# A change to a kernel

A Trainium2 kernel in Tile for eight cores. Each change is traced through the code before it is run; then its result is given, and at the end why.

## The inputs

From the reference program:

~~~python
D_MODEL = 1024
BATCH = 1
SEQ = 256
DEPTH = 1
CHUNK = 64
N_META = 16
CONV_CH = D_MODEL
CONV_WIDTH = 31
FOX_HEADS = 16
FOX_HEAD_DIM = 64
FOX_WIDTH = FOX_HEADS * FOX_HEAD_DIM
Q_BLOCK = 128
N_EXPERTS = 32
TOP_K = 4
D_EXPERT = D_MODEL
SWIGLU_ALPHA = 1.702
SWIGLU_LIMIT = 7.0
MOE_BLOCK = 256
RMS_EPS = 1e-5
LN_EPS = 1e-5
FORGET_BIAS_INIT = 3.0
OFF_GLU = 0
OFF_Q = OFF_GLU + 2 * CONV_CH
OFF_K = OFF_Q + FOX_WIDTH
OFF_V = OFF_K + FOX_WIDTH
OFF_F = OFF_V + FOX_WIDTH
OFF_GA = OFF_F + FOX_HEADS
OFF_GB = OFF_GA + D_MODEL
IN_COLS = OFF_GB + D_MODEL
kernel_name = 'hybrid_conv_fox_moe_streaming_block'
_drawn_inputs = setup_float32
def setup_float32(seed: int = 0) -> dict:
    key = jax.random.key(0)
    ks = jax.random.split(key, 24)
    f32 = jnp.float32
    nrm = lambda k, shape, s: jax.random.normal(k, shape, f32) * s
    b_in = nrm(ks[4], (DEPTH, IN_COLS), 0.02).at[:, OFF_F:OFF_GA].add(FORGET_BIAS_INIT)
    return {
        'x': nrm(ks[0], (BATCH, SEQ, D_MODEL), 1.0),
        'meta_tokens': nrm(ks[1], (N_META, D_MODEL), 1.0),
        'attn_norm_g': 1.0 + nrm(ks[2], (DEPTH, D_MODEL), 0.05),
        'w_in': nrm(ks[3], (DEPTH, D_MODEL, IN_COLS), D_MODEL ** -0.5),
        'b_in': b_in,
        'conv_w': nrm(ks[5], (DEPTH, CONV_WIDTH, CONV_CH), CONV_WIDTH ** -0.5),
        'conv_b': nrm(ks[6], (DEPTH, CONV_CH), 0.02),
        'conv_ln_g': 1.0 + nrm(ks[7], (DEPTH, CONV_CH), 0.05),
        'conv_ln_b': nrm(ks[8], (DEPTH, CONV_CH), 0.02),
        'w_conv_out': nrm(ks[9], (DEPTH, CONV_CH, D_MODEL), CONV_CH ** -0.5),
        'w_attn_out': nrm(ks[10], (DEPTH, FOX_WIDTH, D_MODEL), FOX_WIDTH ** -0.5),
        'w_mix_out': nrm(ks[11], (DEPTH, D_MODEL, D_MODEL), D_MODEL ** -0.5),
        'ffn_norm_g': 1.0 + nrm(ks[12], (DEPTH, D_MODEL), 0.05),
        'router_w': nrm(ks[13], (DEPTH, D_MODEL, N_EXPERTS), D_MODEL ** -0.5),
        'router_b': nrm(ks[14], (DEPTH, N_EXPERTS), 0.01),
        'w_gu': nrm(ks[15], (DEPTH, N_EXPERTS, D_MODEL, 2 * D_EXPERT), D_MODEL ** -0.5),
        'b_gu': nrm(ks[16], (DEPTH, N_EXPERTS, 2 * D_EXPERT), 0.01),
        'w_down': nrm(ks[17], (DEPTH, N_EXPERTS, D_EXPERT, D_MODEL), D_EXPERT ** -0.5),
        'b_down': nrm(ks[18], (DEPTH, N_EXPERTS, D_MODEL), 0.01),
        'final_norm_g': 1.0 + nrm(ks[19], (D_MODEL,), 0.05),
    }
def setup_float32(seed=0):
    import zlib
    import numpy as np
    out = dict(_drawn_inputs(seed))
    spreads = {}
    factors = {'b_gu': 8.0, 'b_down': 8.0}
    for name, (base, spread) in spreads.items():
        noise = np.random.default_rng([zlib.crc32(name.encode()), seed]).standard_normal(out[name].shape)
        drawn = base * np.exp(spread * noise) if base else spread * noise
        out[name] = __import__('jax').numpy.asarray(drawn.astype(out[name].dtype))
    for name, factor in factors.items():
        out[name] = (out[name] * factor).astype(out[name].dtype)
    return out
def setup_inputs():
    return {k: jnp.asarray(v).astype(jnp.bfloat16) for k, v in setup_float32(0).items()}
~~~

## The kernel

This version passes the check below. Parts that the changes do not touch are left out, as marked.

~~~python
import contextlib
import concourse.bass as bass
from concourse import mybir
BF = mybir.dt.bfloat16
F32 = mybir.dt.float32
OP = mybir.AluOpType
AF = mybir.ActivationFunctionType
AXL = mybir.AxisListType
GROUP = [list(range(8))]
AX = ("core_a", "core_b", "hbm")
CAP = 64
NE = 4
def input_shard_spec():
    return {
        "w_gu": (None, AX, None, None),
        "w_down": (None, AX, None, None),
        "b_gu": (None, AX, None),
        "b_down": (None, AX, None),
        "conv_w": (None, None, AX),
        "conv_b": (None, AX),
        "conv_ln_g": (None, AX),
        "conv_ln_b": (None, AX),
# ... lines 23 to 26 left out
def kernel(tc, ins, outs):
# ... lines 28 to 30 left out
    with es:
        const = es.enter_context(tc.tile_pool(name="const", bufs=1))
        wp = es.enter_context(tc.tile_pool(name="wp", bufs=8))
        sp_pid = nc.sync.partition_id()
        gp = nc.gpsimd
        mid = contextlib.ExitStack()
        early = mid.enter_context(tc.tile_pool(name="early", bufs=1))
        xt = early.tile([128, 2, 1024], BF, name="xt")
        mt = early.tile([16, 1024], BF, name="mt")
        wfl = early.tile([128, 16], BF, name="wfl")
        wfall = early.tile([128, 8, 16], BF, name="wfall")
        weights = [[wp.tile([128, 8, 1024], BF, name="wt") for _ in range(3)]]
# ... lines 43 to 47 left out
        rowa = early.tile([39, 128], BF, name="rowa")
        rowb = early.tile([10, 128], BF, name="rowb")
# ... lines 50 to 53 left out
        wf = early.tile([128, 8, 2], BF, name="wf")
        bf2 = early.tile([2, 1], BF, name="bf2")
        wgrp = {}
        chain = []
        DEPTH = 4
        def sload(out, in_, throttle=True):
            d = nc.sync.dma_start(out=out, in_=in_)
            if throttle and len(chain) >= DEPTH:
                tc.add_manual_dep(d.ins, chain[-DEPTH].ins.name, mybir.DependencyInfo(mybir.DependencyClass.Sync, mybir.DependencyReason.DATA), reason="dma depth")
            chain.append(d)
        def wcols(name, off, throttle=True):
            w = early.tile([128, 8, 128], BF, name="w_" + name, tag="wg", bufs=5)
            for hf in range(2):
                sload(w[:, 4 * hf:4 * hf + 4, :], win[:, 4 * hf:4 * hf + 4, bass.ds(sp_pid * 128 + off, 128)], throttle)
            wgrp[name] = w
# ... lines 69 to 77 left out
        wco = const.tile([128, 8, 128], BF, name="wco")
        wao = const.tile([128, 8, 128], BF, name="wao")
        for w, nm in ((wco, "w_conv_out"), (wao, "w_attn_out")):
            sload(w[:], ins[nm][0].rearrange("(p k) c -> p k c", k=8))
        wmix = const.tile([128, 1024], BF, name="wmix")
# ... lines 83 to 86 left out
        xo = const.tile([128, 256], BF, name="xo")
        grow = const.tile([4, 2, 256], BF, name="grow")
        rw = const.tile([128, 8, 32], BF, name="rw")
        rbb = const.tile([32, 32], BF, name="rbb")
        bgg = const.tile([8, NE, 128], BF, name="bgg")
        bgu = const.tile([8, NE, 128], BF, name="bgu")
        bdn = const.tile([NE, 1024], BF, name="bdn")
# ... lines 94 to 100 left out
        def wload(out, in_, throttle):
            sload(out, in_, throttle)
            if smalls and len(chain) % 2:
                o, i = smalls.pop(0)
                nc.sync.dma_start(out=o, in_=i)
# ... lines 106 to 122 left out
        for e in range(NE):
            if e > 0:
                weights.append([wp.tile([128, 8, 1024], BF, name="wt") for _ in range(3)])
            load_expert(e, weights[e], lambda o, i: wload(o, i, e < 3), 2 if e == 0 else 0)
        warm = const.tile([128, 2], F32, name="warm")
        nc.vector.memset(warm[:], 0.0)
        ident = const.tile([128, 128], BF, name="ident")
        gp.memset(ident[:], 1.0)
        gp.affine_select(out=ident[:], in_=ident[:], pattern=[[-1, 128]], compare_op=OP.is_equal, fill=0.0, base=0, channel_multiplier=1)
        onesf = const.tile([128, 128], F32, name="onesf")
        nc.vector.memset(onesf[:], 1.0)
        mhalf = const.tile([128, 3], F32, name="mhalf")
        nc.vector.memset(mhalf[:], -0.5)
        identf = const.tile([128, 128], F32, name="identf")
        gp.tensor_copy(identf[:], ident[:])
        cmask = const.tile([128, 128], BF, name="cmask")
        gp.memset(cmask[:], 0.0)
        gp.affine_select(out=cmask[:], in_=cmask[:], pattern=[[-1, 128]], compare_op=OP.is_ge, fill=-1.0e30, base=0, channel_multiplier=1)
        dv_pid = nc.vector.partition_id()
        selx = early.tile([128, 2, 32], BF, name="selx")
        gp.memset(selx[:], 0.0)
        selh = early.tile([2, 2, 128], BF, name="selh")
        for h in range(2):
            gp.tensor_copy(selh[:, h, :], ident[0:2, h:h + 1].to_broadcast([2, 128]))
        lnw = const.tile([128, 1], BF, name="lnw")
        gp.memset(lnw[:], 1.0 / 1024)
        ones4 = early.tile([2, 272], F32, name="ones4")
# ... lines 150 to 156 left out
        ps = mid.enter_context(tc.tile_pool(name="ps", bufs=2, space=bass.MemoryType.PSUM))
        BA, BB, BQ, BK, BV, BGA, BGB, CB, LG, LB = range(10)
        ET = mybir.EngineType
        order = tc.manual_schedule(engines={ET.PE, ET.Activation, ET.DVE})
        order.__enter__()
        V, A, T = nc.vector, nc.scalar, nc.tensor
        sqj = early.tile([128, 1024], BF, name="sqj")
        sqk = early.tile([128, 1024], BF, name="sqk", tag="dg")
        ssq = early.tile([128, 4], F32, name="ssq")
        gp.memset(ssq[:], 1.0)
        glu = early.tile([128, 286], BF, name="glu")
        gp.memset(glu[:, 0:14], 0.0)
        A.activation(warm[:, 0:1], warm[:, 1:2], AF.Exp)
        ob16 = onesf[:].bitcast(BF)
        def spin(p, n):
            for _ in range(n):
                T.matmul(p[:, 0:256], ob16[:, 0:128], ob16, start=True, stop=True, skip_group_check=True)
        spin(ps.tile([128, 512], F32, name="acc"), 20)
        pra = ps.tile([128, 39], BF, name="tr")
        T.transpose(pra[:], rowa[:], ident[0:39, 0:39])
        cola = const.tile([128, 8], F32, name="cola")
        V.tensor_copy(cola[:], pra[:, 0:8])
        hcw = early.tile([128, 31], F32, name="hcw")
        V.tensor_scalar(out=hcw[:], in0=pra[:, 8:39], scalar1=0.5, scalar2=None, op0=OP.mult)
        diag = early.tile([128, 31, 128], BF, name="diag")
        def pool_diags(a, b):
            for w in range(a, b):
                gp.tensor_scalar(out=diag[:, w, :], in0=ident[:], scalar1=hcw[:, w:w + 1], scalar2=None, op0=OP.mult)
        pool_diags(0, 6)
        todo = list(range(11, 31))
        def diags(n):
            for _ in range(min(n, len(todo))):
                w = todo.pop(0)
                V.tensor_scalar(out=diag[:, w, :], in0=ident[:], scalar1=hcw[:, w:w + 1], scalar2=None, op0=OP.mult)
        xnT = early.tile([128, 8, 272], BF, name="xnT")
        for k in range(8):
            pt = ps.tile([128, 272], BF, name=("tr", "sc", "mm", "acc")[k % 4])
# ... lines 194 to 199 left out
            else:
                A.mul(xnT[:, k, :], pt[:], cola[:, k:k + 1])
        A.activation(sqj[0:16, :], mt[:], AF.Square, scale=1.0 / 32, accum_out=ssq[0:16, 2:3])
        for t in range(2):
            V.tensor_copy(selx[:, t, 16 * t:16 * t + 16], ident[:, bass.ds(dv_pid * 16, 16)])
        V.scalar_tensor_tensor(out=sqk[:], in0=xt[:, 1, :], scalar=1.0 / 1024, in1=xt[:, 1, :], op0=OP.mult, op1=OP.mult, accum_out=ssq[:, 1:2])
        A.activation(sqj[:, 0:512], xt[:, 0, 0:512], AF.Square, scale=1.0 / 32, accum_out=ssq[:, 0:1])
        V.scalar_tensor_tensor(out=sqk[:, 0:512], in0=xt[:, 0, 512:1024], scalar=1.0 / 1024, in1=xt[:, 0, 512:1024], op0=OP.mult, op1=OP.mult, accum_out=ssq[:, 3:4])
        rst = early.tile([128, 3], F32, name="rst")
        V.tensor_scalar(out=ssq[:, 1:3], in0=ssq[:, 1:3], scalar1=1e-5, scalar2=None, op0=OP.add)
        gp.tensor_tensor(out=rst[:, 1:3], in0=ssq[:, 1:3], in1=mhalf[:, 0:2], op=OP.pow)
        V.tensor_scalar(out=ssq[:, 0:1], in0=ssq[:, 0:1], scalar1=ssq[:, 3:4], scalar2=1e-5, op0=OP.add, op1=OP.add)
        gp.tensor_tensor(out=rst[:, 0:1], in0=ssq[:, 0:1], in1=mhalf[:, 0:1], op=OP.pow)
        for w in range(6, 11):
            A.mul(diag[:, w, :], ident[:], hcw[:, w:w + 1])
        rbc = early.tile([128, 272], F32, name="rbc")
        def mm8(name, lo=0):
            w = wgrp[name]
            p = ps.tile([128, 272], F32, name="mm")
            for k in range(8):
                T.matmul(p[:, 0:272 - lo], w[:, k, :], xnT[:, k, lo:272], start=(k == 0), stop=(k == 7))
            return p
        def scaled(name, p, lo=0):
            o = early.tile([128, 272], F32, name="o_" + name, tag="o", bufs=3)
            V.tensor_tensor(out=o[:, 0:272 - lo], in0=p[:, 0:272 - lo], in1=rbc[:, lo:272], op=OP.mult)
            return o
        pb = mm8("b")
        pa = mm8("a")
        pxo = ps.tile([128, 256], F32, name="sc")
# ... lines 229 to 231 left out
        dgr = early.tile([128, 272], F32, name="dgr")
        diags(2)
        V.tensor_scalar(out=dgr[:, 144:272], in0=ident[:], scalar1=rst[:, 1:2], scalar2=None, op0=OP.mult)
        V.tensor_scalar(out=dgr[0:16, 0:16], in0=ident[0:16, 0:16], scalar1=rst[0:16, 2:3], scalar2=None, op0=OP.mult)
        diags(1)
        V.tensor_scalar(out=dgr[:, 16:144], in0=ident[:], scalar1=rst[:, 0:1], scalar2=None, op0=OP.mult)
        prb = ps.tile([128, 272], F32, name="tr")
        T.matmul(prb[:, 0:16], onesf[0:16, :], dgr[0:16, 0:16], start=True, stop=True)
        T.matmul(prb[:, 16:272], onesf[:], dgr[:, 16:272], start=True, stop=True)
        prow = ps.tile([128, 10], BF, name="tr")
        T.transpose(prow[:], rowb[:], ident[0:10, 0:10])
        V.tensor_copy(wf[:], wfall[:, :, bass.ds(dv_pid * 2, 2)])
        pf = ps.tile([128, 272], F32, name="acc")
# ... lines 245 to 248 left out
        colv = const.tile([128, 10], F32, name="colv")
        V.tensor_copy(colv[:], prow[:])
        half = const.tile([128, 10], F32, name="half")
        V.tensor_scalar(out=half[:], in0=colv[:], scalar1=0.5, scalar2=None, op0=OP.mult)
        ob = scaled("b", pb)
        sgb = early.tile([128, 272], F32, name="sgb")
        A.activation(sgb[:], ob[:], AF.Tanh, bias=half[:, BB:BB + 1], scale=0.5)
        A.copy(xo[:], pxo[:])
        oa = scaled("a", pa)
        V.tensor_scalar(out=oa[:], in0=oa[:], scalar1=colv[:, BA:BA + 1], scalar2=None, op0=OP.add)
        V.scalar_tensor_tensor(out=glu[:, 14:286], in0=sgb[:], scalar=1.0, in1=oa[:], op0=OP.add, op1=OP.mult)
        pc = ps.tile([128, 256], F32, name="acc")
        diags(5)
        bff = early.tile([2, 1], F32, name="bff")
        gp.tensor_copy(bff[:], bf2[:])
        zf = early.tile([2, 272], F32, name="zf")
        V.tensor_tensor(out=zf[:], in0=pf[0:2, :], in1=rbc[0:2, :], op=OP.mult)
        V.tensor_scalar(out=zf[:], in0=zf[:], scalar1=bff[:], scalar2=None, op0=OP.add)
        za = early.tile([2, 272], F32, name="za")
        A.activation(za[:], zf[:], AF.Abs)
# ... lines 269 to 272 left out
        V.tensor_scalar(out=zf[:], in0=zf[:], scalar1=0.0, scalar2=8.0, op0=OP.min, op1=OP.mult)
        A.activation(za[:], za[:], AF.Ln, bias=1.0)
        V.scalar_tensor_tensor(out=za[:], in0=za[:], scalar=8.0, in1=zf[:], op0=OP.mult, op1=OP.subtract)
        cum = zf
        V.tensor_tensor_scan(out=cum[:], data0=ones4[:], data1=za[:], initial=0.0, op0=OP.mult, op1=OP.add)
        ub = early.tile([128, 256], BF, name="ub")
        V.tensor_scalar(out=ub[:], in0=pc[:], scalar1=colv[:, CB:CB + 1], scalar2=None, op0=OP.add)
        usq = early.tile([128, 256], BF, name="usq")
        A.activation(usq[:], pc[:], AF.Square, bias=colv[:, CB:CB + 1])
        u = early.tile([128, 256], F32, name="u")
        A.activation(u[:], pc[:], AF.Identity, bias=colv[:, CB:CB + 1])
        A.activation(warm[:, 0:1], warm[:, 1:2], AF.Exp)
        pk = mm8("k")
        pst = ps.tile([128, 4], F32, name="tr")
# ... lines 287 to 290 left out
        stl = early.tile([128, 4], F32, name="stl")
        V.tensor_copy(stl[:], pst[:])
        stall = const.tile([128, 8, 4], F32, name="stall")
# ... lines 294 to 298 left out
        kT = early.tile([128, 272], BF, name="kT")
        A.activation(kT[:], ok[:], AF.Identity, bias=colv[:, BK:BK + 1])
        pq = mm8("q", lo=16)
        oq = scaled("q", pq, lo=16)
        qT = early.tile([128, 256], BF, name="qT")
        V.tensor_scalar(out=qT[:], in0=oq[:, 0:256], scalar1=colv[:, BQ:BQ + 1], scalar2=None, op0=OP.add)
        chi = early.tile([2, 272], BF, name="chi")
        A.copy(chi[:], cum[:])
        clo = early.tile([2, 272], BF, name="clo")
        V.tensor_tensor(out=clo[:], in0=cum[:], in1=chi[:], op=OP.subtract)
        mx = early.tile([128, 4], F32, name="mx")
        sm = early.tile([128, 4], F32, name="sm")
        pT_A = early.tile([128, 2, 256], BF, name="pT_A")
        pT_M = early.tile([16, 2, 256], BF, name="pT_M")
        pT_B = early.tile([128, 2, 128], BF, name="pT_B")
        sps, prs = [], []
        def scores(i):
            qt, h = i // 2, i % 2
            nk = 144 + 128 * qt
            sp = ps.tile([128, 272], F32, name="sc")
# ... lines 319 to 325 left out
            p = early.tile([128, 272], BF, name="P%d" % i)
            A.activation(p[:, 0:nk], sp[:, 0:nk], AF.Exp, bias=mx[:, i:i + 1], scale=0.125, accum_out=sm[:, i:i + 1])
            prs.append(p)
        def normalise(i):
            nk = 144 + 128 * (i // 2)
            p = prs[i]
            V.reciprocal(sm[:, i:i + 1], sm[:, i:i + 1])
            V.tensor_scalar(out=p[:, 0:nk], in0=p[:, 0:nk], scalar1=sm[:, i:i + 1], scalar2=None, op0=OP.mult)
        scores(0)
        scores(1)
        vt = []
        for i, (lo, n) in enumerate(((0, 16), (16, 128), (144, 128))):
            pv = ps.tile([128, 272], F32, name="mm")
            for k in range(8):
                T.matmul(pv[0:n, 0:128], xnT[:, k, lo:lo + n], wgrp["v"][:, k, :], start=(k == 0), stop=(k == 7))
            v = early.tile([128, 128], BF, name="v%d" % i)
            A.mul(v[0:n, :], pv[0:n, 0:128], rst[0:n, (2, 0, 1)[i]:(2, 0, 1)[i] + 1])
            vt.append(v)
        st = early.tile([128, 4], F32, name="st")
        V.reduce_sum(st[:], stall[:].rearrange("p r s -> p s r"), axis=AXL.X)
        msq = early.tile([128, 2], F32, name="msq")
        V.tensor_tensor(out=msq[:], in0=st[:, 0:2], in1=st[:, 0:2], op=OP.mult)
        V.tensor_tensor(out=msq[:], in0=st[:, 2:4], in1=msq[:], op=OP.subtract)
        rn = early.tile([128, 4], F32, name="rn")
        V.tensor_scalar(out=msq[:], in0=msq[:], scalar1=0.0, scalar2=1e-5, op0=OP.max, op1=OP.add)
        gp.tensor_tensor(out=rn[:, 0:2], in0=msq[:], in1=mhalf[:, 0:2], op=OP.pow)
        normalise(0)
        normalise(1)
        V.scalar_tensor_tensor(out=rn[:, 2:4], in0=st[:, 0:2], scalar=-1.0, in1=rn[:, 0:2], op0=OP.mult, op1=OP.mult)
        dg = early.tile([128, 4, 128], F32, name="dg")
# ... lines 356 to 359 left out
        tA = ps.tile([128, 2, 256], BF, name="tr")
        tM = ps.tile([16, 2, 256], BF, name="tr")
        tB = ps.tile([128, 2, 128], BF, name="mm")
        def ptrans(i):
            qt, h = i // 2, i % 2
            qs = slice(qt * 128, qt * 128 + 128)
            T.transpose(tM[:, h, qs], prs[i][:, 0:16], ident[:])
            T.transpose(tA[:, h, qs], prs[i][:, 16:144], ident[:])
            if qt == 1:
                T.transpose(tB[:, h, :], prs[i][:, 144:272], ident[:])
        ptrans(0)
        ptrans(1)
        plb = ps.tile([128, 2, 256], F32, name="acc")
# ... lines 373 to 375 left out
        V.tensor_tensor(out=u[:], in0=u[:], in1=plb[:, 0, :], op=OP.mult)
        V.tensor_tensor(out=u[:], in0=u[:], in1=plb[:, 1, :], op=OP.add)
        lth = early.tile([128, 256], F32, name="lth", tag="sgb")
        A.activation(lth[:], u[:], AF.Tanh, bias=half[:, LB:LB + 1], scale=half[:, LG:LG + 1])
        z = early.tile([128, 256], F32, name="z")
        V.tensor_scalar(out=z[:], in0=u[:], scalar1=colv[:, LG:LG + 1], scalar2=colv[:, LB:LB + 1], op0=OP.mult, op1=OP.add)
        sl = early.tile([128, 256], BF, name="sl")
        V.scalar_tensor_tensor(out=sl[:], in0=lth[:], scalar=1.0, in1=z[:], op0=OP.add, op1=OP.mult)
        sall = const.tile([128, 8, 256], BF, name="sall")
        aall = const.tile([128, 8, 256], BF, name="aall")
        def agc(dst, src, nm):
            with tc.collective(replica_groups=GROUP, shared_outs=[dst[:]], sems=1, stream=nm) as cc:
                (r,) = cc.sems
                n = cc.remote_dma_broadcast_einops(dst[:], src[:], remote_sem=r, repeat="R (p k) f -> S (R p) k f", sizes={"k": 8})
                cc.wait_inc(r, n, acquire=[dst[:]])
# ... lines 391 to 396 left out
        po = ps.tile([128, 256], F32, name="acc")
# ... lines 398 to 402 left out
        at = early.tile([128, 256], BF, name="at")
        V.tensor_scalar(out=at[:], in0=po[:], scalar1=colv[:, BV:BV + 1], scalar2=None, op0=OP.add)
        agc(aall, at, "a")
        tg = []
        for i, nm in enumerate(("ga", "gb")):
            og = scaled(nm, mm8(nm, lo=16), lo=16)
            g = const.tile([128, 256], F32, name="t" + nm)
            A.activation(g[:], og[:, 0:256], AF.Tanh, bias=half[:, BGA + i:BGA + i + 1], scale=0.5)
            tg.append(g)
        order.__exit__(None, None, None)
        mid.close()
        mid = contextlib.ExitStack()
        late = mid.enter_context(tc.tile_pool(name="late", bufs=1, reuse_waits="tile"))
        ps = mid.enter_context(tc.tile_pool(name="ps2", bufs=1, space=bass.MemoryType.PSUM, reuse_waits="tile"))
        ut = late.tile([128, 128], BF, name="ut")
        gp.memset(ut[:], 1.0)
        gp.affine_select(out=ut[:], in_=ut[:], pattern=[[1, 128]], compare_op=OP.is_gt, fill=0.0, base=0, channel_multiplier=-1)
        ones = late.tile([128, 128], BF, name="ones")
        gp.memset(ones[:], 1.0)
        iota = late.tile([128, CAP], F32, name="iota")
        gp.iota(iota[:], pattern=[[1, CAP]], base=1, channel_multiplier=0, allow_small_or_imprecise_dtypes=True)
        b4 = late.tile([128, 4, 32], F32, name="b4")
        for c in range(1, 4):
            gp.tensor_tensor(out=b4[:, 0, :], in0=(identf[:, 0:32] if c == 1 else b4[:, 0, :]), in1=identf[:, 32 * c:32 * c + 32], op=OP.add)
        gp.tensor_copy(b4[:, 1:4, :], b4[:, 0:1, :].to_broadcast([128, 3, 32]))
        b4f = b4[:].rearrange("p a b -> p (a b)")
        sum32 = late.tile([128, 2, 32], BF, name="sum32")
        gp.memset(sum32[:], 0.0)
        for t in range(2):
            gp.tensor_tensor(out=sum32[:, t, 16 * t:16 * t + 16], in0=b4[:, 0, 0:16], in1=b4[:, 0, 16:32], op=OP.add)
        rwf = late.tile([128, 8, 32], F32, name="rwf")
        selr = late.tile([128, 4, 128], BF, name="selr", tag="G2")
# ... lines 435 to 437 left out
        selc = late.tile([4, 128], BF, name="selc")
        gp.memset(selc[:], 1.0)
        gp.affine_select(out=selc[:], in_=selc[:], pattern=[[1, 128]], compare_op=OP.is_ge, fill=0.0, base=0, channel_multiplier=-32)
        gp.affine_select(out=selc[:], in_=selc[:], pattern=[[-1, 128]], compare_op=OP.is_ge, fill=0.0, base=31, channel_multiplier=32)
        pA = ps.tile([128, 256], F32, name="b0")
        for k in range(8):
            nc.tensor.matmul(pA[:], wco[:, k, :], sall[:, k, :], start=(k == 0), stop=(k == 7))
        m1 = late.tile([128, 256], F32, name="m1", tag="g")
        nc.vector.scalar_tensor_tensor(out=m1[:], in0=tg[0][:], scalar=1.0, in1=pA[:], op0=OP.add, op1=OP.mult)
        pB = ps.tile([128, 256], F32, name="b1")
        for k in range(8):
            nc.tensor.matmul(pB[:], wao[:, k, :], aall[:, k, :], start=(k == 0), stop=(k == 7))
        m2 = late.tile([128, 256], F32, name="m2", tag="uu")
        nc.vector.scalar_tensor_tensor(out=m2[:], in0=tg[1][:], scalar=1.0, in1=pB[:], op0=OP.add, op1=OP.mult)
        mg = late.tile([128, 256], BF, name="mg")
        nc.vector.scalar_tensor_tensor(out=mg[:], in0=m1[:], scalar=0.5, in1=m2[:], op0=OP.mult, op1=OP.add)
        def a2a(dst, srcs, stream):
            with tc.collective(replica_groups=GROUP, shared_outs=[dst[:]], sems=1, stream=stream) as cc:
                (r,) = cc.sems
                n = 0
                for t in range(2):
                    n += cc.remote_dma_broadcast_einops(dst[:, t, :], srcs[t][:], remote_sem=r, rearrange="R (S p) n -> S (R p) n", sizes={"S": 8})
                cc.wait_inc(r, n, acquire=[dst[:]])
        def ag(dst, src, stream):
            with tc.collective(replica_groups=GROUP, shared_outs=[dst], sems=1, stream=stream) as cc:
                (r,) = cc.sems
                n = cc.remote_dma_broadcast_einops(dst, src, remote_sem=r, repeat="R (c t p) n -> S (R p) c t n", sizes={"t": 2, "p": 16})
                cc.wait_inc(r, n, acquire=[dst])
        def gather_sum(p, src):
            for t in range(2):
                for c in range(4):
                    nc.tensor.matmul(p[32 * c:32 * c + 32, :], sum32[:, t, :], src[:, t, c * 256:c * 256 + 256], start=False, stop=(t == 1), tile_position=(0, 32 * c), skip_group_check=True)
        def tok_rstd(src, tag):
            junk = late.tile([128, 256], BF, name="junk")
            sq = late.tile([128, 1], F32, name="sq" + tag)
            nc.scalar.activation(junk[:], src, AF.Square, scale=1.0 / 32, accum_out=sq[:])
            pr = ps.tile([128, 1], F32, name="b3")
            nc.tensor.matmul(pr[:], b4f, sq[:], start=True, stop=True)
            rs = late.tile([128, 1], F32, name="rs" + tag)
            nc.vector.tensor_scalar(out=sq[:], in0=pr[:], scalar1=1e-5, scalar2=None, op0=OP.add)
            gp.tensor_tensor(out=rs[:], in0=sq[:], in1=mhalf[:, 0:1], op=OP.pow)
            return rs
        mixps = []
        for t in range(2):
            mixp = late.tile([128, 1024], BF, name="mixp%d" % t)
            for hh in range(2):
                pm = ps.tile([128, 512], F32, name="b%d" % (4 + 2 * t + hh))
# ... lines 485 to 490 left out
        mixr = late.tile([128, 2, 1024], BF, name="mixr")
        a2a(mixr, mixps, "m")
        fng = late.tile([128, 2, 256], BF, name="fng")
        pfg = ps.tile([128, 2, 256], F32, name="b3")
# ... lines 495 to 497 left out
        for c in range(4):
            prw = ps.tile([128, 2, 32], F32, name="b%d" % (4 + c))
# ... lines 500 to 502 left out
        ph = ps.tile([128, 256], F32, name="b2")
# ... lines 504 to 506 left out
        h2f = late.tile([128, 256], F32, name="h2f")
        nc.vector.tensor_tensor(out=h2f[:], in0=ph[:], in1=fg, op=OP.mult)
        hn = late.tile([128, 256], BF, name="hn")
        nc.vector.tensor_scalar(out=hn[:], in0=h2f[:], scalar1=rs[:], scalar2=None, op0=OP.mult)
        hnall = late.tile([128, 4, 2, 256], BF, name="hnall")
        ag(hnall[:], hn[:], "h")
        h2 = late.tile([128, 256], F32, name="h2")
        nc.scalar.copy(h2[:], ph[:])
        pht = ps.tile([128, 2, 128], F32, name="b0")
        for hh in range(2):
            nc.tensor.transpose(pht[:, hh, :], h2f[:].rearrange("p (n h) -> p h n", h=2)[:, hh, :], identf[:])
        hT = late.tile([128, 2, 4, 32], F32, name="hT")
        nc.vector.tensor_copy(hT[:].rearrange("p a c b -> p (a c b)"), pht[:].rearrange("p a b -> p (a b)"))
        plg = ps.tile([32, 32], F32, name="b1")
# ... lines 521 to 523 left out
        lg = late.tile([32, 32], F32, name="lg")
        nc.vector.scalar_tensor_tensor(out=lg[:], in0=plg[:], scalar=rs[0:32, :], in1=rbb[:], op0=OP.mult, op1=OP.add)
        m8 = late.tile([32, 8], F32, name="m8")
        nc.vector.max(m8[:], lg[:])
        nm = late.tile([32, 1], F32, name="nm")
        nc.vector.tensor_scalar(out=nm[:], in0=m8[:, 0:1], scalar1=-1.0, scalar2=None, op0=OP.mult)
        ex = late.tile([32, 32], F32, name="ex")
        nc.scalar.activation(ex[:], lg[:], AF.Exp, bias=nm[:])
        gs = late.tile([32, 1], F32, name="gs")
        gt = late.tile([32, 32], F32, name="gt")
        nc.vector.scalar_tensor_tensor(out=gt[:], in0=lg[:], scalar=m8[:, 3:4], in1=ex[:], op0=OP.is_ge, op1=OP.mult, accum_out=gs[:])
        nc.vector.reciprocal(gs[:], gs[:])
        nc.vector.tensor_scalar(out=gt[:], in0=gt[:], scalar1=gs[:], scalar2=None, op0=OP.mult)
        gl = late.tile([128, 2, NE], F32, name="gl")
# ... lines 538 to 543 left out
        idle = ps.tile([128, 512], F32, name="b2")
        for _ in range(14):
            T.matmul(idle[:], ones[:], wmix[:, 0:512], start=True, stop=True, skip_group_check=True)
        mk = late.tile([128, 2, NE], BF, name="mk")
        V.tensor_scalar(out=mk[:], in0=gl[:], scalar1=0.0, scalar2=None, op0=OP.is_gt)
        pp = ps.tile([128, 3, NE], F32, name="b1")
# ... lines 550 to 554 left out
        pos = late.tile([128, 2, NE], F32, name="pos")
        V.scalar_tensor_tensor(out=pos[:], in0=pp[:, 0:2, :], scalar=1.0, in1=mk[:], op0=OP.add, op1=OP.mult)
        glb = late.tile([128, 2, NE], BF, name="glb")
        gp.tensor_copy(glb[:], gl[:])
        gh = late.tile([128, 2, NE], F32, name="gh")
        gp.tensor_scalar(out=gh[:], in0=gl[:], scalar1=0.5, scalar2=None, op0=OP.mult)
        def bc(ap, n):
            return ap.unsqueeze(3).to_broadcast([128, 2, n, CAP])
        def one_hot(S, es, eng):
            n = len(es)
            eng.tensor_tensor(out=S[:], in0=iota[:].unsqueeze(1).unsqueeze(1).to_broadcast([128, 2, n, CAP]), in1=bc(pos[:, :, es[0]:es[0] + n], n), op=OP.is_equal)
        def gather(S, n, xe, banks):
            per = 2 if n > 1 else 8
            for kk in range(8 // per):
                pgx = ps.tile([128, per, n * CAP], F32, name=banks[kk])
                for j in range(per):
                    k = kk * per + j
                    for t in range(2):
                        T.matmul(pgx[:, j, :], hnall[:, k // 2, t, (k % 2) * 128:(k % 2) * 128 + 128], S[:, t].rearrange("p e c -> p (e c)"), start=(t == 0), stop=(t == 1))
                if kk % 2 == 0:
                    V.tensor_copy(xe[kk][:], pgx[:])
                else:
                    A.copy(xe[kk][:], pgx[:])
        def combine_matrix(GT, S, es, eng, bank, s0=0):
            n = len(es)
            G2 = late.tile([128, 2, n, 2, CAP], BF, name="G2")
            for d in range(2):
                eng.tensor_tensor(out=G2[:, :, :, d, :], in0=S[:, :, es[0] - s0:es[0] - s0 + n, :], in1=bc(gh[:, :, es[0]:es[0] + n], n), op=OP.mult)
            pgt = ps.tile([2 * CAP, 2, n, 128], BF, name=bank)
            for t in range(2):
                for i in range(n):
                    T.transpose(pgt[:, t, i, :], G2[:, t, i].rearrange("p d c -> p (d c)"), ident[:])
            A.copy(GT[:, :, 0:n, :], pgt[:])
        pbt = ps.tile([128, 2, NE, 8], BF, name="b0")
# ... lines 589 to 591 left out
        bT = late.tile([128, 2, NE, 8], F32, name="bT")
        A.copy(bT[:], pbt[:])
        S = late.tile([128, 2, NE, CAP], BF, name="S")
        one_hot(S, range(NE), V)
        xe = [late.tile([128, 2, NE * CAP], BF, name="xe%d" % kk) for kk in range(4)]
        gather(S, NE, xe, ["b4", "b5", "b6", "b7"])
        mcnt = late.tile([1, 1], F32, name="mcnt")
        V.reduce_max(mcnt[:], pp[0:1, 2, :], axis=AXL.X)
        over = late.tile([1, 1], mybir.dt.int32, name="over")
        V.tensor_scalar(out=over[:], in0=mcnt[:], scalar1=float(CAP), scalar2=None, op0=OP.is_gt)
        def spin_late(p, start):
            T.matmul(p, ones[:], hnall[:].rearrange("p c t n -> p (c t n)")[:, 0:384], start=start, stop=True, skip_group_check=True)
        def up_half(e, w, x, bank):
            p = ps.tile([128, 8, CAP], F32, name=bank)
            for k in range(8):
                for j in range(8):
                    T.matmul(p[:, j, :], w[:, k, j * 128:j * 128 + 128], x(k), start=(k == 0 and j == 0), stop=(k == 7), skip_group_check=True)
            return p
        def biased(p, gu, e, name):
            o = late.tile([128, 8, CAP], BF, name=name)
            V.tensor_tensor(out=o[:], in0=p[:], in1=bT[:, gu, e, :].unsqueeze(2).to_broadcast([128, 8, CAP]), op=OP.add)
            return o
        def act_gate(pg, e):
            g = biased(pg, 0, e, "g")
            V.tensor_scalar(out=g[:], in0=g[:], scalar1=7.0, scalar2=None, op0=OP.min)
            tt = late.tile([128, 8, CAP], BF, name="tt")
            A.activation(tt[:], g[:], AF.Tanh, scale=0.851)
            h = late.tile([128, 8, CAP], BF, name="h", bufs=2)
            V.scalar_tensor_tensor(out=h[:], in0=tt[:], scalar=1.0, in1=g[:], op0=OP.add, op1=OP.mult)
            return h
        def act_up(pu, h, e):
            uu = biased(pu, 1, e, "uu")
            V.tensor_scalar(out=uu[:], in0=uu[:], scalar1=7.0, scalar2=-7.0, op0=OP.min, op1=OP.max)
            act = late.tile([128, 8, CAP], BF, name="act", bufs=3)
            V.scalar_tensor_tensor(out=act[:], in0=uu[:], scalar=1.0, in1=h[:], op0=OP.add, op1=OP.mult)
            return act
        def down(pyc, act, wd, c, ks, last=False):
            for k in ks:
                d = k % 2
                T.matmul(pyc[CAP * d:CAP * d + CAP, :], act[:, k, :], wd[:, 2 * c + k // 4, (k % 4) * 256:(k % 4) * 256 + 256], start=(k < 2), stop=(k >= 6 or (last and k >= 4)), skip_group_check=True)
        CH = (0, 3, 1, 2)
        def down_all(act, wd, tag, banks):
            ys = []
            for hh in range(2):
                py = ps.tile([2 * CAP, 2, 256], F32, name=banks[hh])
                for c in range(2):
                    down(py[:, c, :], act, wd, CH[2 * hh + c], range(8))
                y = late.tile([2 * CAP, 512], BF, name="y%s%d" % (tag, hh))
                A.copy(y[:], py[:].rearrange("p a b -> p (a b)"))
                ys.append(y)
            return ys
        def xs(e):
            return lambda k: xe[k // 2][:, k % 2, e * CAP:e * CAP + CAP]
        def down_pair(act2, wd2, banks):
            ys = []
            for hh in range(2):
                py = ps.tile([2 * CAP, 2, 256], F32, name=banks[hh])
                for c in range(2):
                    for k in range(8):
                        for d in range(2):
                            T.matmul(py[CAP * d:CAP * d + CAP, c, :], act2[d][:, k, :], wd2[d][:, 2 * CH[2 * hh + c] + k // 4, (k % 4) * 256:(k % 4) * 256 + 256], start=(k == 0), stop=(k == 7), skip_group_check=True)
                y = late.tile([2 * CAP, 512], BF, name="yp%d" % hh)
                A.copy(y[:], py[:].rearrange("p a b -> p (a b)"))
                ys.append(y)
            return ys
        GT = late.tile([2 * CAP, 2, 2, 128], BF, name="GT")
        GP = late.tile([2 * CAP, 2, 128], BF, name="GP")
        accs = {}
        def combine(t, GTv, ys):
            for hh in range(2):
                T.matmul(accs[t, hh][:], GTv, ys[hh][:], start=False, stop=False, skip_group_check=True)
        acts = []
        for e in range(2):
            h = act_gate(up_half(e, weights[e][0], xs(e), "b%d" % (2 * e)), e)
            acts.append(act_up(up_half(e, weights[e][1], xs(e), "b%d" % (2 * e + 1)), h, e))
        Gp = late.tile([128, 2, 2, CAP], BF, name="Gp")
        gp.tensor_tensor(out=Gp[:], in0=S[:, :, 0:2, :], in1=bc(gh[:, :, 0:2], 2), op=OP.mult)
        pgp = ps.tile([2 * CAP, 2, 128], BF, name="b7")
        for t in range(2):
            T.transpose(pgp[:, t, :], Gp[:, t].rearrange("p e c -> p (e c)"), ident[:])
        A.copy(GP[:], pgp[:])
        combine_matrix(GT, S, [2, 3], gp, "b6")
        pgl = ps.tile([NE, 2, 128], BF, name="b7")
        for t in range(2):
            T.transpose(pgl[:, t, :], glb[:, t, :], ident[:])
        glT = late.tile([NE, 2, 128], BF, name="glT")
        A.copy(glT[:], pgl[:])
        h = act_gate(up_half(2, weights[2][0], xs(2), "b2"), 2)
        yp = down_pair(acts, [weights[0][2], weights[1][2]], ["b4", "b5"])
        for t in range(2):
            for hh in range(2):
                accs[t, hh] = ps.tile([128, 512], F32, name=("b6", "b7", "b0", "b1")[2 * t + hh])
                for i in range(2):
                    cc = CH[2 * hh + i] * 256
                    T.matmul(accs[t, hh][:, i * 256:i * 256 + 256], glT[:, t, :], bdn[:, cc:cc + 256], start=(i == 0), stop=False, skip_group_check=True)
        act2 = act_up(up_half(2, weights[2][1], xs(2), "b3"), h, 2)
        wx = [wp.tile([128, 8, 1024], BF, name="wt") for _ in range(3)]
        bx = [w[0:1].rearrange("p k c -> p (k c)") for w in (wco, wao)]
        pe = late.tile([128, 2, 1], F32, name="pe")
        ge = late.tile([128, 2, 1], F32, name="ge")
        Sx = late.tile([128, 2, CAP], BF, name="Sx")
        Gx = late.tile([128, 2, CAP], BF, name="Gx")
        GTx = late.tile([CAP, 2, 128], BF, name="GTx")
        xx = late.tile([128, 8, CAP], BF, name="xx")
        ax = late.tile([128, 8, CAP], BF, name="ax")
        gx = late.tile([CAP, 512], BF, name="gx", tag="g")
        tx = late.tile([CAP, 512], BF, name="tx", tag="tt")
        ux = late.tile([CAP, 512], BF, name="ux", tag="uu")
        yx = late.tile([CAP, 1024], BF, name="yx", tag="mixp0")
        bk = [ps.tile([128, 512], F32, name="b%d" % i) for i in (2, 4, 5)]
        flag = nc.values_load(over[0:1, 0:1], min_val=0, max_val=1)
        with tc.If(flag > 0):
            with tc.For_i(0, NE) as e:
                ed = bass.ds(e, 1)
                for i in range(2):
                    nc.sync.dma_start(out=wx[i][:], in_=ins["w_gu"][0, ed, :, i * 1024:i * 1024 + 1024].rearrange("e (k p) c -> p (e k) c", p=128))
                nc.sync.dma_start(out=wx[2][:], in_=ins["w_down"][0, ed].rearrange("e (k p) c -> p (e k) c", p=128))
                for i in range(2):
                    nc.sync.dma_start(out=bx[i], in_=ins["b_gu"][0, ed, i * 1024:i * 1024 + 1024])
                V.tensor_copy(pe[:], pos[:, :, ed])
                V.tensor_copy(ge[:], gh[:, :, ed])
                with tc.For_i(0, 3):
                    V.tensor_scalar(out=pe[:], in0=pe[:], scalar1=-float(CAP), scalar2=None, op0=OP.add)
                    V.tensor_tensor(out=Sx[:], in0=iota[:].unsqueeze(1).to_broadcast([128, 2, CAP]), in1=pe[:].to_broadcast([128, 2, CAP]), op=OP.is_equal)
                    V.tensor_tensor(out=Gx[:], in0=Sx[:], in1=ge[:].to_broadcast([128, 2, CAP]), op=OP.mult)
                    for t in range(2):
                        T.matmul(bk[2][0:CAP, t * 128:t * 128 + 128], Gx[:, t, :], ident[:], start=True, stop=True)
                    A.copy(GTx[:].rearrange("p t n -> p (t n)"), bk[2][0:CAP, 0:256])
                    for k in range(8):
                        for t in range(2):
                            T.matmul(bk[0][:, k * CAP:k * CAP + CAP], hnall[:, k // 2, t, (k % 2) * 128:(k % 2) * 128 + 128], Sx[:, t, :], start=(t == 0), stop=(t == 1))
                    A.copy(xx[:].rearrange("p k c -> p (k c)"), bk[0][:, 0:8 * CAP])
                    for n in range(2):
                        ns = slice(n * 512, n * 512 + 512)
                        for i in range(2):
                            T.matmul(bk[i][0:CAP, :], ones[0:1, 0:CAP], bx[i][:, ns], start=True, stop=False)
                            for k in range(8):
                                T.matmul(bk[i][0:CAP, :], xx[:, k, :], wx[i][:, k, ns], start=False, stop=(k == 7))
                        V.tensor_scalar(out=gx[:], in0=bk[0][0:CAP, :], scalar1=7.0, scalar2=None, op0=OP.min)
                        A.activation(tx[:], gx[:], AF.Tanh, scale=0.851)
                        V.scalar_tensor_tensor(out=gx[:], in0=tx[:], scalar=1.0, in1=gx[:], op0=OP.add, op1=OP.mult)
                        V.tensor_scalar(out=ux[:], in0=bk[1][0:CAP, :], scalar1=7.0, scalar2=-7.0, op0=OP.min, op1=OP.max)
                        V.scalar_tensor_tensor(out=ux[:], in0=ux[:], scalar=1.0, in1=gx[:], op0=OP.add, op1=OP.mult)
                        for q in range(4):
                            T.matmul(bk[2][:, q * CAP:q * CAP + CAP], ux[:, q * 128:q * 128 + 128], ident[0:CAP, 0:CAP], start=True, stop=True)
                        A.copy(ax[:, 4 * n:4 * n + 4, :].rearrange("p k c -> p (k c)"), bk[2][:, 0:4 * CAP])
                    for n in range(2):
                        for k in range(8):
                            T.matmul(bk[n][0:CAP, :], ax[:, k, :], wx[2][:, k, n * 512:n * 512 + 512], start=(k == 0), stop=(k == 7))
                        for i in range(2):
                            at = CH.index(2 * n + i) * 256
                            A.copy(yx[:, at:at + 256], bk[n][0:CAP, i * 256:i * 256 + 256])
                    for t in range(2):
                        for hh in range(2):
                            T.matmul(accs[t, hh][:], GTx[:, t, :], yx[:, hh * 512:hh * 512 + 512], start=False, stop=False, skip_group_check=True)
        for t in range(2):
            combine(t, GP[:, t, :], yp)
        y2 = down_all(act2, weights[2][2], "2", ["b4", "b5"])
        for t in range(2):
            combine(t, GT[:, t, 0, :], y2)
        pg3 = up_half(3, weights[3][0], xs(3), "b2")
        e = NE - 1
        h3 = act_gate(pg3, e)
        act3 = late.tile([128, 8, CAP], BF, name="act", bufs=3)
        wu, x3 = weights[e][1], xs(e)
        sqv = late.tile([128, 2], F32, name="sqv")
        for q in range(4):
            pub = ps.tile([128, 512], F32, name=("b3", "b4", "b5", "b3")[q])
            pu = pub[:, 0:2 * CAP].rearrange("p (j n) -> p j n", j=2)
            for k in range(8):
                for j in range(2):
                    T.matmul(pu[:, j, :], wu[:, 2 * q + k // 4, (k % 4) * 256 + j * 128:(k % 4) * 256 + j * 128 + 128], x3(k), start=(k == 0 and j == 0), stop=(k == 7), skip_group_check=True)
                if 1 <= k <= 3:
                    spin_late(pub[:, 128:512], False)
            uq = late.tile([128, 2, CAP], BF, name="uq", bufs=2)
            V.tensor_tensor(out=uq[:], in0=pu, in1=bT[:, 1, e, 2 * q:2 * q + 2].unsqueeze(2).to_broadcast([128, 2, CAP]), op=OP.add)
            V.tensor_scalar(out=uq[:], in0=uq[:], scalar1=7.0, scalar2=-7.0, op0=OP.min, op1=OP.max)
            V.scalar_tensor_tensor(out=act3[:, 2 * q:2 * q + 2, :], in0=uq[:], scalar=1.0, in1=h3[:, 2 * q:2 * q + 2, :], op0=OP.add, op1=OP.mult)
        GTz = late.tile([2 * CAP, 2, 2, 128], BF, name="GTz", tag="yp0")
        gp.memset(GTz[:], 0.0)
        for j in range(2):
            js = slice(CAP * j, CAP * j + CAP)
            gp.tensor_copy(GTz[js, j], GT[js, :, 1, :])
        zt = late.tile([128, 2, 256], BF, name="zt", tag="y20")
        aT = late.tile([2 * CAP, 128], BF, name="aT")
        def acc_of(t, c):
            i = CH.index(c)
            return accs[t, i // 2][:, (i % 2) * 256:(i % 2) * 256 + 256]
        def combine_chunk(c, y):
            mo = late.tile([128, 2, 256], BF, name="moep%d" % c)
            for t in range(2):
                T.matmul(acc_of(t, c), GT[:, t, 1, :], y[:], start=False, stop=True, skip_group_check=True)
                if t == 0:
                    V.tensor_copy(mo[:, t, :], acc_of(t, c))
                else:
                    A.copy(mo[:, t, :], acc_of(t, c))
            return mo
        swapf = late.tile([128, 2, 64], F32, name="swapf", tag="xx")
        for i in range(2):
            gp.tensor_copy(swapf[:, i, :], identf[:, 64 - 64 * i:128 - 64 * i])
        def open_sum(bank, sel):
            p = ps.tile([128, 256], F32, name=bank)
            T.matmul(p[:], sel, h2[:], start=True, stop=False, skip_group_check=True)
            return p
        A.activation(sqv[:, 0:1], warm[:, 1:2], AF.Sqrt)
        ylast, moeps = None, []
        wd = weights[e][2]
        for c in range(4):
            py = ps.tile([2 * CAP, 256], F32, name="b%d" % (4 + c % 2))
            down(py[:], act3, wd, c, range(4))
            if c == 0:
                pz = open_sum("b2", identf[:])
                pt = ps.tile([2 * CAP, 128], BF, name="b3")
                T.transpose(pt[:], act3[:, 6:8, :].rearrange("p j n -> p (j n)"), ident[:])
                A.copy(aT[:], pt[:])
            if c == 1:
                pzt = ps.tile([128, 512], F32, name="b3")
                T.matmul(pzt[:], aT[:], GTz[:].rearrange("p j t n -> p (j t n)"), start=True, stop=True)
                V.tensor_copy(zt[:].rearrange("p j n -> p (j n)"), pzt[:])
            if c == 2:
                pz2 = open_sum("b3", swapf[:].rearrange("p a b -> p (a b)"))
            yprev = ylast
            if c < 3:
                if c > 0:
                    moeps.append(combine_chunk(c - 1, yprev))
                down(py[:], act3, wd, c, range(4, 8))
            else:
                down(py[:], act3, wd, c, range(4, 6), True)
            ylast = late.tile([2 * CAP, 256], BF, name="ysl%d" % c)
            A.copy(ylast[:], py[:])
        moeps.append(combine_chunk(2, yprev))
        for t in range(2):
            for k in (6, 7):
                T.matmul(acc_of(t, 3), zt[:, k - 6, t * 128:t * 128 + 128], wd[:, 7, (k % 4) * 256:(k % 4) * 256 + 256], start=False, stop=False, skip_group_check=True)
        parts = ((0, 2), (2, 3), (3, 4))
        moer = [late.tile([128, c1 - c0, 2, 256], BF, name="moer%d" % i, tag=("mixr", "hT", "xe0")[i]) for i, (c0, c1) in enumerate(parts)]
        yall = [late.tile([128, c1 - c0, 2, 129], F32, name="yall%d" % i, tag=("hnall", "S", "g")[i]) for i, (c0, c1) in enumerate(parts)]
        ysq = late.tile([128, 129], F32, name="ysq")
        acc = ysq[:, 128:129]
        yo = ysq[:].bitcast(BF)[:, 0:256]
        def exchange(i):
            c0, c1 = parts[i]
            with tc.collective(replica_groups=GROUP, shared_outs=[moer[i][:]], sems=1, stream="m2%d" % i) as cc:
                (r,) = cc.sems
                n = 0
                for c in range(c0, c1):
                    n += cc.remote_dma_broadcast_einops(moer[i][:, c - c0], moeps[c][:], remote_sem=r, rearrange="R (S p) t n -> S (R p) t n", sizes={"S": 8})
                cc.wait_inc(r, n, acquire=[moer[i][:]])
        def finish(i):
            c0, c1 = parts[i]
            lo = 32 * (c0 ^ 2)
            rows, rows2 = slice(32 * c0, 32 * c1), slice(lo, lo + 32 * (c1 - c0))
            for t in range(2):
                for c in range(c0, c1):
                    for p, b in ((pz, c), (pz2, c ^ 2)):
                        T.matmul(p[32 * b:32 * b + 32, :], sum32[:, t, :], moer[i][:, c - c0, t, :], start=False, stop=(t == 1), tile_position=(0, 32 * b), skip_group_check=True)
            V.tensor_tensor(out=yo[rows, :], in0=pz[rows, :], in1=fng[rows, 1, :], op=OP.mult)
            junk = late.tile([128, 256], BF, name="junk")
            A.activation(junk[rows2, :], pz2[rows2, :], AF.Square, scale=1.0 / 32, accum_out=acc[rows, :])
            ag(yall[i][:], ysq[rows, :], "y%d" % i)
        exchange(0)
        exchange(1)
        moeps.append(combine_chunk(3, ylast))
        exchange(2)
        for i in range(3):
            finish(i)
        ssq = [y[:].rearrange("p c t n -> p t c n")[:, :, :, 128] for y in yall]
        V.reduce_sum(sqv[:], ssq[0], axis=AXL.X)
        V.scalar_tensor_tensor(out=sqv[:], in0=sqv[:], scalar=1e-5, in1=ssq[1][:, :, 0], op0=OP.add, op1=OP.add)
        rsv = late.tile([128, 2], F32, name="rsv")
        for t in range(2):
            A.activation(rsv[:, t:t + 1], ssq[2][:, t], AF.Sqrt, bias=sqv[:, t:t + 1])
        yt = [late.tile([128, 1024], BF, name="yt%d" % t, tag="mixp%d" % t) for t in range(2)]
        for t in range(2):
            V.reciprocal(rsv[:, t:t + 1], rsv[:, t:t + 1])
            V.tensor_scalar(out=yt[t][:, 0:512].rearrange("p (c n) -> p c n", c=2), in0=yall[0][:].bitcast(BF)[:, 0:2, t, 0:256], scalar1=rsv[:, t:t + 1], scalar2=None, op0=OP.mult)
            nc.sync.dma_start(out=out[0, t * 128:t * 128 + 128, 0:512], in_=yt[t][:, 0:512])
        for t in range(2):
            V.tensor_scalar(out=yt[t][:, 512:768], in0=yall[1][:].bitcast(BF)[:, 0, t, 0:256], scalar1=rsv[:, t:t + 1], scalar2=None, op0=OP.mult)
            A.mul(yt[t][:, 768:1024], yall[2][:].bitcast(BF)[:, 0, t, 0:256], rsv[:, t:t + 1])
            nc.sync.dma_start(out=out[0, t * 128:t * 128 + 128, 512:1024], in_=yt[t][:, 512:1024])
        order.__exit__(None, None, None)
        mid.close()
~~~

## The check

Each version is built for the chip and then run in the instruction-level simulator with its race detector on. The run must end, and the outputs must be finite and agree with the reference within bounds. A version can fail by a data race, a semaphore race, a deadlock, NaN or inf, wrong values, a read of memory that it has not written, or a refusal by the build. The simulator fills memory that was never written with NaN and refuses most reads of bytes that still belong to an earlier tile. Tile gives a tile its slot at its first write; tiles of one tag take their slots in the order in which the code first writes them, while other ready work may be reordered; a deadlock over slots is found when the kernel is built.

## Change 1, to the kernel above

~~~diff
--- before.py
+++ after.py
@@ -793,7 +793,6 @@
             p = ps.tile([128, 256], F32, name=bank)
             T.matmul(p[:], sel, h2[:], start=True, stop=False, skip_group_check=True)
             return p
-        A.activation(sqv[:, 0:1], warm[:, 1:2], AF.Sqrt)
         ylast, moeps = None, []
         wd = weights[e][2]
         for c in range(4):
@@ -860,10 +859,9 @@
         V.scalar_tensor_tensor(out=sqv[:], in0=sqv[:], scalar=1e-5, in1=ssq[1][:, :, 0], op0=OP.add, op1=OP.add)
         rsv = late.tile([128, 2], F32, name="rsv")
         for t in range(2):
-            A.activation(rsv[:, t:t + 1], ssq[2][:, t], AF.Sqrt, bias=sqv[:, t:t + 1])
+            gp.tensor_scalar(out=rsv[:, t:t + 1], in0=ssq[2][:, t], scalar1=sqv[:, t:t + 1], scalar2=-0.5, op0=OP.add, op1=OP.pow)
         yt = [late.tile([128, 1024], BF, name="yt%d" % t, tag="mixp%d" % t) for t in range(2)]
         for t in range(2):
-            V.reciprocal(rsv[:, t:t + 1], rsv[:, t:t + 1])
             V.tensor_scalar(out=yt[t][:, 0:512].rearrange("p (c n) -> p c n", c=2), in0=yall[0][:].bitcast(BF)[:, 0:2, t, 0:256], scalar1=rsv[:, t:t + 1], scalar2=None, op0=OP.mult)
             nc.sync.dma_start(out=out[0, t * 128:t * 128 + 128, 0:512], in_=yt[t][:, 0:512])
         for t in range(2):
~~~

### Trace

1. The diff, hunk by hunk.
- Hunk 1 removes `A.activation(sqv[:, 0:1], warm[:, 1:2], AF.Sqrt)`: a one-column write of `sqv` (late pool, [128, 2] F32) and a read of `warm`.
- Hunk 2a replaces two ScalarE Sqrt calls by two `gp.tensor_scalar` calls: out `rsv[:, t:t+1]`, in0 `ssq[2][:, t]` (a view of `yall2`, tag "g"), scalar1 pointer `sqv[:, t:t+1]`, scalar2 -0.5, add then pow.
- Hunk 2b removes `V.reciprocal` in place on `rsv[:, t:t+1]`.
- No PSUM bank, tag or hand-written semaphore changes.

2. Removed write of `sqv`. Does any reader depend on it? The next access is `V.reduce_sum(sqv[:], ssq[0], axis=AXL.X)`, which writes both columns. `ssq[0]` is [128, 2, 2] after the rearrange p c t n -> p t c n and the index 128, so X reduces the c axis to [128, 2]. `V.scalar_tensor_tensor` then rewrites both columns. The removed value in column 0 was never consumed, so it was a table warm-up. Tag order: `sqv` has its own name, so its first write moves later to the reduce, and no other tile shares its slot. `warm` is initialised by the memset and has other readers. Closed.

3. Shape of the new operand. `yall[2]` is [128, 1, 2, 129]; rearranged it is [128, 2, 1, 129], and index 128 gives [128, 2, 1]. `ssq[2][:, t]` is [128, 1]. The output `rsv[:, t:t+1]` is [128, 1]. `sqv[:, t:t+1]` is [128, 1] F32. The shapes agree for t = 0 and t = 1.

4. Legality on GpSimd. Is any operand in PSUM? `rsv`, `yall2` and `sqv` all come from the `late` pool, which is SBUF. Is a pointer scalar on this engine used elsewhere? `pool_diags` gives `gp.tensor_scalar` a pointer `hcw[:, w:w+1]` with an immediate pattern of one op. Pow on this engine is used in `gp.tensor_tensor(... op=OP.pow)` with `mhalf` as exponent. The new form mixes a pointer scalar1 with an immediate scalar2; `V.tensor_scalar(out=ssq[:, 0:1], ..., scalar1=ssq[:, 3:4], scalar2=1e-5, op0=OP.add, op1=OP.add)` shows the mixed form for VectorE. Pow as op1 with an immediate on GpSimd is not shown in the printed lines, and the Trainium skill does not say it is barred. All operands are F32, so no low-precision question arises. A small risk remains here.

5. Arithmetic. Before: Sqrt(ssq2 + sqv), then reciprocal. After: (ssq2 + sqv) ** -0.5. With sqv = sum of chunks 0 and 1 + 1e-5 + chunk 2, the addition of chunk 3 completes the mean square plus eps. The scale 1/32 in the Square gives the division by 1024. The base is positive, at least 1e-5, so pow gives no NaN. With the reciprocal gone the factor is not inverted twice. For base 4, old 1/2, new 0.5. Equal.

6. Who writes `ssq[2]`, and is the order kept? `finish(2)` calls `ag(yall[2][:], ysq[rows, :], "y2")`; its `cc.wait_inc(r, n, acquire=[dst])` acquires the whole tile. Does that cover a GpSimd reader rather than ScalarE? Tile tracks dependencies through the tile's access history for every engine, so the gp read depends on the acquire. Other readers of `yall[2]` are unchanged: `A.mul(yt[t][:, 768:1024], ...)`.

7. Cross-engine ordering. `sqv` is written by VectorE and read by GpSimd; `rsv` is written by GpSimd and read by VectorE and ScalarE. Tile generates these semaphores from RAW edges. GpSimd core skew: each instruction reads and writes the same partitions, so every core uses its own 16. `rsv` columns 0 and 1 are disjoint. No race appears.

8. Does the manual schedule matter? Could GpSimd's place make a cycle? The printed `tc.manual_schedule(engines={ET.PE, ET.Activation, ET.DVE})` exits before the late pool, yet a second `order.__exit__` ends the kernel, so a re-entry lies in left-out lines; its engine set is unseen. In program order the gp pair comes after the collectives and the V reduce and before the V multiplies, whichever engines are fixed. VectorE waits for gp t=0, gp waits for VectorE's earlier `sqv` write and `yall2`. Nothing on GpSimd waits on a later VectorE output, so no cycle forms.

9. ScalarE neighbours. With Sqrt gone, Square, copy and `A.mul` remain on ScalarE from there on; table loads are inserted by the compiler, and the Trainium skill states relu, copy and similar cheap functions appear in every set. No function loses a load it needed.

10. Weighing. No data, slot or semaphore fault was found. The riskiest new access is the GpSimd read of `ssq[2][:, t]`, closed by `cc.wait_inc(r, n, acquire=[dst])`; the residual doubt is builder acceptance of add/pow with a mixed scalar pair on GpSimd. The forecast is a pass.

Verdict before the run: it passes the check (chance of passing: 88 in 100).

### Result

The version was refused by the build.

~~~text
AssertionError: tensor_scalar on nc.gpsimd: op0=add and op1=pow must each be one of bypass, add, subtract, mult, max, min, is_equal, is_gt, is_ge, is_le, is_lt, the Pool engine's TENSOR_SCALAR op set (neuron-cc: NCC_IXCG966 "Instruction engine check failed (Pool)"; a bit-vector op pair is a Vector-engine-only form there, NCC_IBIR766). not_equal and the bit-vector ops run on nc.vector.tensor_scalar; divide, pow, mod and abs_max on neither engine's tensor_scalar
~~~

## Trying a fix

The build refuses a `tensor_scalar` on `nc.gpsimd` with op0=add and op1=pow. Its list of allowed operations holds add but not pow, and it says that pow is refused in `tensor_scalar` on VectorE as well. The only printed line with that pair is the new write of `rsv[:, t:t + 1]`, so change 1 set the refusal off. Step 4 left this form as a doubt but did not find the refusal. The other printed `gp.tensor_scalar` calls, in `pool_diags` and for `gh`, use mult alone. A repair that keeps this work on GpSimd has to supply (ssq[2] + sqv) ** -0.5 through forms that Pool takes. `gp.tensor_tensor` already does both halves: add for `b4`, and pow with `mhalf` as exponent for `rst`, `rn` and `rs`. Splitting the line keeps the power on GpSimd and leaves Sqrt and the reciprocal out.

~~~diff
--- before.py
+++ after.py
@@ -860,5 +860,6 @@
         rsv = late.tile([128, 2], F32, name="rsv")
         for t in range(2):
-            gp.tensor_scalar(out=rsv[:, t:t + 1], in0=ssq[2][:, t], scalar1=sqv[:, t:t + 1], scalar2=-0.5, op0=OP.add, op1=OP.pow)
+            gp.tensor_tensor(out=rsv[:, t:t + 1], in0=ssq[2][:, t], in1=sqv[:, t:t + 1], op=OP.add)
+            gp.tensor_tensor(out=rsv[:, t:t + 1], in0=rsv[:, t:t + 1], in1=mhalf[:, 0:1], op=OP.pow)
         yt = [late.tile([128, 1024], BF, name="yt%d" % t, tag="mixp%d" % t) for t in range(2)]
         for t in range(2):
~~~

Both instructions use forms that the kernel already builds, and every operand is a [128, 1] F32 column in SBUF. `mhalf` lives in `const` and holds -0.5. The second instruction reads what the first wrote, on the same partitions, and Tile orders that pair. No tile is added, so no space total changes. The remaining risk is a second fault hidden by the refusal, such as an order that the left-out schedule lines decide; it seems small. Chance of passing: 92 in 100.

The patched version passed the check.

The run confirms that the build takes the split form and that the check passes; the patched version was not run on a chip. The patch cures the fault: `pow` stays on GpSimd, and Sqrt and the reciprocal stay out. It gives up the one-instruction form, with four Pool instructions in place of two. The sum could also be formed on VectorE, as is done for `sq`.

## Why change 1 failed

The case turns on one rule, which the message supplies: the set of allowed operations belongs to the instruction on its engine, and each op of the pair is tested on its own. The mixed pointer and immediate scalars are not what the build objects to. Before the change these lines kept clear of the rule, because the root was a ScalarE activation and the inverse a VectorE reciprocal, so no `tensor_scalar` had to raise to a power.

On a chip. The build refuses this version, so no program exists and nothing reaches a chip.

The trace in hindsight. Step 4 reached the right place but left it at "A small risk remains here", which was too light. It took "Pow on this engine is used in `gp.tensor_tensor(... op=OP.pow)`" as support for pow in another instruction, and then leaned on finding no rule against it.

The printed code gave a hint, though not proof. Every `pow` in the kernel as printed is a `gp.tensor_tensor` against `mhalf`, as in `gp.tensor_tensor(out=rs[:], in0=sq[:], in1=mhalf[:, 0:1], op=OP.pow)`. Just before that line, `nc.vector.tensor_scalar(out=sq[:], in0=pr[:], scalar1=1e-5, scalar2=None, op0=OP.add)` adds the epsilon alone, where one two-op `tensor_scalar` would have done if it were allowed. In the printed lines a whole tile of -0.5 serves only to supply the exponent.

Step 10 named this doubt but still ranked the collective read as the riskiest access. Step 4 also called `pool_diags`'s form "an immediate pattern of one op"; its `scalar2` is None, so it has no immediate.

To carry over. When a change puts a new op into an instruction, as `pow` into `tensor_scalar` here, check each op against that instruction's own op set on that engine; that another instruction on the same engine takes the op, as `tensor_tensor` takes `pow`, does not carry over. A constant tile kept only as an exponent operand is a sign that the immediate form may be refused.
